# A change to a kernel

A Trainium2 kernel in raw Bass for eight cores. Each change is traced through the code before it is run; then its result is given, and at the end why.

## The inputs

From the reference program:

~~~python
D_MODEL = 1024
BATCH = 4
SEQ = 4096
DEPTH = 2
N_MIXERS = 2
MLSTM_HEADS = 4
MLSTM_DQK = D_MODEL // (2 * MLSTM_HEADS)
MLSTM_DV = D_MODEL // MLSTM_HEADS
MLSTM_QK = MLSTM_HEADS * MLSTM_DQK
MLSTM_V = MLSTM_HEADS * MLSTM_DV
MLSTM_IN = 2 * MLSTM_QK + 2 * MLSTM_V + 2 * MLSTM_HEADS
CHUNK = 64
SCONV_WIDTH = D_MODEL
CONV_K = 3
D_FF = 2816
EPS = 1e-6
def setup_inputs(seed: int = 0) -> dict:
    key = jax.random.key(seed)
    ks = jax.random.split(key, 24)
    f32 = jnp.float32
    def nrm(k, shape, scale):
        return jax.random.normal(k, shape, f32) * scale
    def gain(k, shape):
        return 1.0 + 0.02 * jax.random.normal(k, shape, f32)
    b_i = 0.1 * jax.random.normal(ks[3], (MLSTM_HEADS,), f32)
    b_f = 3.0 + 0.5 * jax.random.normal(ks[4], (MLSTM_HEADS,), f32)
    return {
        "x": jax.random.normal(ks[0], (BATCH, SEQ, D_MODEL), f32),
        "l0_norm_mix": gain(ks[1], (D_MODEL,)),
        "l0_mlstm_w_in": nrm(ks[2], (D_MODEL, MLSTM_IN), D_MODEL ** -0.5),
        "l0_mlstm_b_gates": jnp.concatenate([b_i, b_f]),
        "l0_mlstm_head_norm": gain(ks[5], (MLSTM_HEADS, MLSTM_DV)),
        "l0_mlstm_w_out": nrm(ks[6], (MLSTM_V, D_MODEL), MLSTM_V ** -0.5),
        "l0_norm_ffn": gain(ks[7], (D_MODEL,)),
        "l0_ffn_w_up": nrm(ks[8], (D_MODEL, 2 * D_FF), D_MODEL ** -0.5),
        "l0_ffn_conv_w": nrm(ks[9], (CONV_K, 2 * D_FF), CONV_K ** -0.5),
        "l0_ffn_conv_b": nrm(ks[10], (2 * D_FF,), 0.02),
        "l0_ffn_w_down": nrm(ks[11], (D_FF, D_MODEL), D_FF ** -0.5),
        "l1_norm_mix": gain(ks[12], (D_MODEL,)),
        "l1_sconv_w_in": nrm(ks[13], (D_MODEL, 3 * SCONV_WIDTH), D_MODEL ** -0.5),
        "l1_sconv_conv_w": nrm(ks[14], (CONV_K, SCONV_WIDTH), CONV_K ** -0.5),
        "l1_sconv_conv_b": nrm(ks[15], (SCONV_WIDTH,), 0.02),
        "l1_sconv_w_out": nrm(ks[16], (SCONV_WIDTH, D_MODEL), SCONV_WIDTH ** -0.5),
        "l1_norm_ffn": gain(ks[17], (D_MODEL,)),
        "l1_ffn_w_up": nrm(ks[18], (D_MODEL, 2 * D_FF), D_MODEL ** -0.5),
        "l1_ffn_conv_w": nrm(ks[19], (CONV_K, 2 * D_FF), CONV_K ** -0.5),
        "l1_ffn_conv_b": nrm(ks[20], (2 * D_FF,), 0.02),
        "l1_ffn_w_down": nrm(ks[21], (D_FF, D_MODEL), D_FF ** -0.5),
        "final_norm": gain(ks[22], (D_MODEL,)),
    }
~~~

## The kernel

This version passes the check below. Parts that the changes do not touch are left out, as marked.

~~~python
import math
import numpy as np
from contextlib import ExitStack
import concourse.bass as bass
import concourse.mybir as mybir
from concourse.bass_utils import run_bass_kernel_spmd
F32 = mybir.dt.float32
BF16 = mybir.dt.bfloat16
AF = mybir.ActivationFunctionType
ALU = mybir.AluOpType
NCORES = 8
D = 1024
KC = 8
NTOK = 2048
HALO = 8
XW = HALO + NTOK
NPC = 16
NPRE = NPC * 128
PAD = 120
DFF = 2816
NFB = 22
EPS = 1e-6
SLOT = 18432
FFN_GROUPS = [[(0, 4), (4, 10), (10, 16), (16, 22)], [(0, 6), (6, 11), (11, 16), (16, 22)]]
SC_GROUPS = [(0, 4), (4, 8)]
TILES = [(4, 415), (415, 826), (826, 1237), (1237, 1648), (1648, 2056)]
XB = 413
V_G = 0
V_FC = 40
V_SC = V_FC + 352
V_HN = V_SC + 32
V_BG = V_HN + 8
V_FLAG = V_BG + 8
V_PM = V_FLAG + 1
NV = V_PM + 1
class Instr:
    __slots__ = ("eng", "fn", "deps", "is_dma", "sem", "semval", "semkey", "lbl", "cost", "prio", "glue", "table", "nbytes",
                 "left", "users", "ready", "end", "pos", "rank", "signals", "sigval", "waits", "known", "seq")
class Prog:
    ENGS = ("pe", "act", "dve", "pool", "sp")
    HOP = 0.2
    STICK = 60
    def __init__(self, nc, stack):
# ... lines 44 to 53 left out
        self.alias = {}
        self.boost = 0
    def _sem(self, name):
        return self.stack.enter_context(self.nc.semaphore(name))
    def add(self, eng, fn, reads=(), writes=(), dma_sem=None, cost=0.2, glue=False, table=None, nbytes=0, after=()):
        ins = Instr()
        ins.eng, ins.fn, ins.is_dma, ins.semkey = eng, fn, dma_sem is not None, dma_sem
        ins.sem, ins.semval, ins.lbl, ins.cost, ins.table, ins.nbytes = None, 0, self.lbl, cost, table, nbytes
        ins.prio, ins.glue = len(self.all) - self.boost, None
        extra = []
        for k in writes:
# ... lines 65 to 96 left out
        for k in writes:
            self.last_w[k] = ins
            self.readers[k] = []
        if glue:
            self.all[-1].glue = ins
        self.all.append(ins)
        return ins
    def order(self):
        glued = set(id(i.glue) for i in self.all if i.glue is not None)
        for i in self.all:
            i.left, i.users, i.ready, i.end, i.pos = len(i.deps), [], 0.0, None, -1
# ... lines 108 to 117 left out
        def offer(i):
            if id(i) not in glued:
                wait[i.eng].append(i)
                soon[i.eng] = min(soon[i.eng], i.ready)
# ... lines 122 to 128 left out
        while n < total:
# ... lines 130 to 145 left out
            i = min(c, key=lambda x: (x.prio, x.seq))
            if e == "act" and i.table not in (None, table):
                same = [x for x in c if x.table in (None, table) and x.prio < i.prio + self.STICK]
                if same:
                    i = min(same, key=lambda x: (x.prio, x.seq))
            c.remove(i)
            while i is not None:
                t = max(free[e], i.ready)
                if e == "act" and i.table is not None and i.table != table:
                    t += 1.3 if table is not None else 0.0
                    table = i.table
# ... lines 157 to 166 left out
                for u in i.users:
                    u.left -= 1
                    hop = self.HOP if (u.eng != e or i.is_dma) else (0.0 if e == "pe" else 0.1)
                    at = i.end + hop
                    if i.is_dma and u.is_dma and u.semkey == i.semkey:
                        at = t + i.cost
                    u.ready = max(u.ready, at)
                    if u.left == 0:
                        offer(u)
                i = i.glue
                if i is not None:
                    assert i.left == 0 and i.eng == e
        self.lists = lists
        self.span = max(i.end for i in self.all)
    def sync(self):
# ... lines 182 to 184 left out
        for i in sorted(self.all, key=lambda x: x.rank):
            k = know[i.eng]
            need = {}
            for d in i.deps:
                if d.is_dma:
                    if i.is_dma and d.semkey == i.semkey:
                        continue
                    key, v = ("d", d.semkey), d.semval
                else:
                    if d.eng == i.eng and not i.is_dma:
                        if i.eng == "pe" or i.pos - d.pos > 100000:
                            continue
# ... lines 197 to 200 left out
            for key, (v, d) in sorted(need.items(), key=lambda x: -x[1][1].rank):
# ... lines 202 to 204 left out
                if not d.is_dma:
                    d.signals = True
                for kk, vv in d.known.items():
                    if k.get(kk, 0) < vv:
# ... lines 209 to 245 left out
            def _(h):
                run("pe", h)
            @block.scalar
            def _(h):
                run("act", h)
            @block.vector
            def _(h):
                run("dve", h)
            @block.gpsimd
            def _(h):
                run("pool", h)
            @block.sync
            def _(h):
                run("sp", h)
CUTS = sorted(set([0, 2, XW] + [264 + 256 * i for i in range(8)] + [a for a, _ in TILES]))
def xkeys(c0, c1, kcs=range(KC)):
    return ["X%d_%d" % (a, kc) for a, b in zip(CUTS[:-1], CUTS[1:]) if a < c1 and b > c0 for kc in kcs]
def build_program():
    nc = bass.Bass("TRN2", target_bir_lowering=False)
    dt_in = lambda n, s: nc.dram_tensor(n, s, F32, kind="ExternalInput").ap()
# ... lines 266 to 276 left out
    y = nc.dram_tensor("y", [D, NTOK], F32, kind="ExternalOutput").ap()
    kview = lambda w: w.rearrange("(kc p) n -> p kc n", p=128)
    with ExitStack() as st:
        P = Prog(nc, st)
        sb = lambda n, s, d: st.enter_context(nc.sbuf_tensor(n, s, d))
        X = sb("X", [128, KC, XW], F32)
        RA = sb("RA", [128, 2 * SLOT], BF16)
        CX = sb("CX", [128, 5 * KC * XB], BF16)
        NSC = 8960
        SC = sb("SC", [128, NSC], F32)
# ... lines 287 to 290 left out
        banks = [st.enter_context(nc.psum_tensor("B%d" % i, [128, 512], F32)) for i in range(8)]
# ... lines 292 to 297 left out
        def free(ap):
            return math.prod(ap.shape[1:])
        def MM(out, lhsT, rhs, start, stop, reads, writes, cost=None):
            P.add("pe", lambda e: e.matmul(out, lhsT=lhsT, rhs=rhs, start=start, stop=stop), reads, writes,
                  cost=cost or max(0.026, free(out) / 2400.0))
        def TR(out, in_, reads, writes):
            P.add("pe", lambda e: e.transpose(out, in_, ident), list(reads) + ["cb"], writes, cost=0.056)
        def ACT(out, in_, func, reads, writes, scale=None, bias=None, accum_out=None, glue=False):
            kw = {}
            if scale is not None:
                kw["scale"] = scale
            if bias is not None:
                kw["bias"] = bias
            if accum_out is not None:
                kw["accum_out"] = accum_out
            table = {AF.Exp: "e", AF.Ln: "e", AF.Silu: "s"}.get(func)
            cost = 0.2 + 0.0008 * free(out) + (0.2 if accum_out is not None else 0.0) + (0.16 if func == AF.Identity else 0.0)
            P.add("act", lambda e: e.activation(out=out, in_=in_, func=func, **kw), reads, writes, cost=cost, table=table, glue=glue)
        def TT(out, in0, in1, op, reads, writes, eng="dve"):
            cost = 0.15 + 0.0011 * free(out) if eng == "dve" else 0.1 + 0.0021 * free(out)
            P.add(eng, lambda e: e.tensor_tensor(out=out, in0=in0, in1=in1, op=op), reads, writes, cost=cost)
        def TS(out, in0, s1, op0, reads, writes, s2=None, op1=None):
            cost = 0.16 + 0.0007 * free(out)
            if op1 is None:
                P.add("dve", lambda e: e.tensor_scalar(out=out, in0=in0, scalar1=s1, scalar2=None, op0=op0), reads, writes, cost=cost)
            else:
                P.add("dve", lambda e: e.tensor_scalar(out=out, in0=in0, scalar1=s1, scalar2=s2, op0=op0, op1=op1), reads, writes, cost=cost)
        def STT(out, in0, scalar, in1, op0, op1, reads, writes):
            P.add("dve", lambda e: e.scalar_tensor_tensor(out=out, in0=in0, scalar=scalar, in1=in1, op0=op0, op1=op1), reads, writes,
                  cost=0.16 + 0.0012 * free(out))
        def CP(out, in_, reads, writes):
            P.add("dve", lambda e: e.tensor_copy(out=out, in_=in_), reads, writes, cost=0.15 + 0.0011 * free(out))
        def DMA(eng, out, in_, reads, writes, sem, after=()):
            P.add(eng, lambda e: e.dma_start(out=out, in_=in_), reads, writes, dma_sem=sem, after=after, cost=0.1 if eng == "sp" else 0.9,
                  nbytes=128 * free(out) * (4 if eng == "sp" else 2))
        def MEMSET(eng, ap, v, writes):
            P.add(eng, lambda e: e.memset(ap, v), [], writes)
        class Bump:
            def __init__(self, lo, hi):
                self.o, self.hi = lo, hi
            def f(self, n):
                n = (n + 1) // 2 * 2
                assert self.o + n <= self.hi, (self.o, n, self.hi)
                ap = SC[:, self.o:self.o + n]
                self.o += n
                return ap
            def b(self, n):
                m = (n + 3) // 4 * 2
                assert self.o + m <= self.hi, (self.o, m, self.hi)
                ap = SC[:, self.o:self.o + m].bitcast(BF16)
                self.o += m
                return ap[:, 0:n]
        def k3(ap, k):
            return ap.rearrange("p (k n) -> p k n", k=k)
        def bcl(ap, k, w):
            return ap.unsqueeze(2).to_broadcast([128, k, w])
        def bcm(ap, k, w):
            return ap.unsqueeze(1).to_broadcast([128, k, w])
# ... lines 356 to 366 left out
        UW = [384, 256]
# ... lines 368 to 398 left out
        XH = 1032
        xt = [X[:, i // 2, XH:XW].bitcast(BF16)[:, 1024 * (i % 2):1024 * (i % 2) + 1024] for i in range(NPC)]
        pkw = [CX[:, 6608 + 512 * i:6608 + 512 * (i + 1)] for i in range(NPC)]
        NXT = 4
        xT = [k3(ring[:, 1024 * i:1024 * (i + 1)], KC) for i in range(NXT)]
        ZT = [odd[:, 512 * i:512 * (i + 1)] for i in range(8)]
# ... lines 405 to 419 left out
        def load_xt(m):
            out = X[:, m, XH:XW].bitcast(BF16).rearrange("p (c d) -> p c d", c=2)
            DMA("pool", out, xp[256 * m:256 * (m + 1), :].rearrange("(c p) d -> p c d", p=128), [], ["xt%d" % m], "xt%d" % m)
# ... lines 423 to 425 left out
        NU = len(units)
        chunks = [(U, lc) for U in range(NU) for lc in units[U]["lcs"]]
        NCH = len(chunks)
        def load_x(U):
            c0, n = units[U]["c0"], units[U]["n"]
            DMA("sp", X[:, :, c0:c0 + n], xmv[:, :, c0:c0 + n], [] if U > 1 else ["xt%d" % (4 - 2 * U)], xkeys(c0, c0 + n), "xld%d" % U,
                after=xt_keys if c0 >= XH else ())
# ... lines 433 to 449 left out
        LNS = math.log(128.0 ** 0.5)
        def pre_load(j):
            P.lbl = "pre_load(%d)" % j
            s, i, q = psm[j % 4], NPC - 1 - j, j % 4
            ACT(pjunk[j % 2], xt[i], AF.Square, ["xt%d" % (i // 2)], ["pj%d" % (j % 2), "pss%d" % q], scale=1.0 / 32.0, accum_out=s["ss"][:, 0:1])
            ACT(s["lm"][:, 0:1], s["ss"][:, 0:1], AF.Ln, ["pss%d" % q], ["plm%d" % q], bias=EPS)
            ACT(s["rs"][:, 0:1], s["lm"][:, 0:1], AF.Exp, ["plm%d" % q], ["prs%d" % q], scale=-0.5)
            ACT(rq[:, i:i + 1], s["lm"][:, 0:1], AF.Exp, ["plm%d" % q], ["rq%d" % i], scale=0.5)
        def pre_T(j):
            P.lbl = "pre_T(%d)" % j
            i, p = NPC - 1 - j, j % NXT
            bk = 2 + j % 2
            for kc in range(KC):
                TR(bankbf[bk][:, kc * 128:(kc + 1) * 128], xt[i][:, kc * 128:(kc + 1) * 128], ["xt%d" % (i // 2)], ["B%d" % bk])
            TT(xT[p], k3(bankbf[bk][:, 0:1024], KC), bcl(vec[:, V_G:V_G + KC], KC, 128), ALU.mult, ["B%d" % bk, "vec"], ["xT%d" % p])
        def pre_GK(j):
            P.lbl = "pre_GK(%d)" % j
            p, s, q = j % NXT, psm[j % 4], j % 4
            bk = 4 + j % 3
            for kc in range(KC):
                MM(banks[7][:, 0:8], xT[p][:, kc, :], Wg[:, kc, :], kc == 0, kc == KC - 1, ["xT%d" % p, "w_g"], ["B7"])
            for kc in range(KC):
                MM(banks[bk][:], xT[p][:, kc, :], Wqk[:, kc, 512:1024], kc == 0, kc == KC - 1, ["xT%d" % p, "w_k%d" % (kc // 4)], ["B%d" % bk])
            STT(s["gl"], banks[7][:, 0:8], s["rs"][:, 0:1], vec[:, V_BG:V_BG + 8], ALU.mult, ALU.add, ["B7", "vec", "prs%d" % q], ["pgl%d" % q])
            ACT(s["e4"], s["gl"][:, 4:8], AF.Exp, ["pgl%d" % q], ["pe4%d" % q], scale=-1.0)
            ACT(s["l4"], s["e4"], AF.Ln, ["pe4%d" % q], ["pl4%d" % q], bias=1.0)
        def pre_w(j):
            P.lbl = "pre_w(%d)" % j
            i, s, q = NPC - 1 - j, psm[j % 4], j % 4
            bk = 4 + j % 3
            MM(banks[7][:, 8:12], trir, s["l4"], True, False, ["cf", "pl4%d" % q], ["B7"])
            MM(banks[7][:, 8:12], ones_f, lacc, False, True, ["cf", "lacc"], ["B7"])
            STT(s["A"], s["gl"][:, 0:4], s["lm"][:, 0:1], banks[7][:, 8:12], ALU.subtract, ALU.subtract, ["pgl%d" % q, "plm%d" % q, "B7"], ["pA%d" % q])
            TT(lacc, lacc, s["l4"], ALU.add, ["lacc", "pl4%d" % q], ["lacc"])
            ACT(s["w"], s["A"], AF.Exp, ["pA%d" % q], ["pw%d" % q])
            TT(k3(pkw[i], 4), k3(banks[bk][:], 4), bcl(s["w"], 4, 128), ALU.mult, ["B%d" % bk, "pw%d" % q], ["pkw%d" % i])
        for j in range(NPC + 2):
# ... lines 487 to 493 left out
        BOOST = 150
        bgq = []
        def tick(k=1):
            while k > 0 and bgq:
                bgq.pop(0)()
                k -= 1
        def norm_unit(U):
            g = units[U]
            c0, n, off, pr = g["c0"], g["n"], g["off"], U % 2
            def sq(kc):
                def f():
                    P.lbl = "normU_sq(%d)" % U
                    xin, xk, b2 = X[:, kc, c0:c0 + n], xkeys(c0, c0 + n, [kc]), kc % 2
                    if kc == 0:
                        TT(uacc[:, 0:n], xin, xin, ALU.mult, xk, ["uacc"], eng="pool")
                        return
                    TT(usq[b2][:, 0:n], xin, xin, ALU.mult, xk, ["usq%d" % b2], eng="pool")
                    o, ok = (uacc, "uacc") if kc < KC - 1 else (usq[b2], "usq%d" % b2)
                    TT(o[:, 0:n], uacc[:, 0:n], usq[b2][:, 0:n], ALU.add, ["uacc", "usq%d" % b2], [ok], eng="pool")
                return f
            def mm():
                P.lbl = "normU_mm(%d)" % U
                bk = fbank()
                MM(banks[bk][:, 0:n], invd_bf[:], usq[1][:, 0:n], True, True, ["usq1", "invd"], ["B%d" % bk])
                ACT(rstd[:, 0:n], banks[bk][:, 0:n], AF.Ln, ["B%d" % bk], ["rstd"], bias=EPS)
                ACT(rstd[:, 0:n], rstd[:, 0:n], AF.Exp, ["rstd"], ["rstd"], scale=-0.5)
            def ap(kc):
                def f():
                    P.lbl = "normU_ap(%d)" % U
                    STT(xn[pr][:, kc, off:off + n], X[:, kc, c0:c0 + n], vec[:, V_G + kc:V_G + kc + 1], rstd[:, 0:n],
                        ALU.mult, ALU.mult, xkeys(c0, c0 + n, [kc]) + ["rstd", "vec"], ["xn%d_%d" % (pr, kc)])
                return f
# ... lines 526 to 528 left out
        def fbank():
            b = fcnt[0] % nfb[0]
            fcnt[0] += 1
            return b
        def blocks(U):
            g = units[U]
            if U == 0:
                return [[b] for b in range(8)], g["n"], g["off"]
            return [[2 * b, 2 * b + 1] for b in range(4)], g["n"], 0
        def proj_mm(bk, W, base, blist, n, src, wkeys, skeys):
            for x_, blk in enumerate(blist):
                for kc in range(KC):
                    MM(banks[bk][:, x_ * n:(x_ + 1) * n], W[:, kc, base + blk * 128:base + (blk + 1) * 128], src(kc),
                       kc == 0, kc == KC - 1, wkeys + [skeys % kc], ["B%d" % bk])
        def QK(U, gi):
            def f():
                P.lbl = "QK(%d,%d)" % (U, gi)
                bl, n, off = blocks(U)
                b = bl[gi]
                pr = U % 2
                bk = fbank()
                isk = b[0] >= 4
                proj_mm(bk, Wqk, 0, b, n, lambda kc: xn[pr][:, kc, off:off + n], ["w_k0", "w_k1"] if isk else ["w_q"], "xn%d_%%d" % pr)
                t = kT if isk else qT
                h0 = b[0] % 4
                dst = t[pr][:, h0:h0 + len(b), off:off + n]
                ACT(dst, k3(banks[bk][:, 0:len(b) * n], len(b)), AF.Copy, ["B%d" % bk], [("kT%d_%d" if isk else "qT%d_%d") % (pr, h0 + x_) for x_ in range(len(b))])
                tick()
            return f
        def OG(U, gi):
            def f():
                P.lbl = "OG(%d,%d)" % (U, gi)
                bl, n, off = blocks(U)
                b = bl[gi]
                pr = U % 2
                bk = fbank()
                w = len(b) * n
                t = ogt[gi % 2][:, 0:w]
                tk = "ogt%d" % (gi % 2)
                proj_mm(bk, Wo, 0, b, n, lambda kc: xn[pr][:, kc, off:off + n], ["slot1a"], "xn%d_%%d" % pr)
                ACT(t, banks[bk][:, 0:w], AF.Exp, ["B%d" % bk], [tk], scale=-1.0)
                ACT(t, t, AF.Ln, [tk], [tk], bias=1.0)
                ACT(t, t, AF.Exp, [tk], [tk], scale=-1.0)
                for x_, vb in enumerate(b):
                    TS(og[pr][:, vb, off:off + n], t[:, x_ * n:(x_ + 1) * n], vec[:, V_HN + vb:V_HN + vb + 1], ALU.mult, [tk, "vec"], ["og%d_%d" % (pr, vb)])
                tick()
            return f
        def WO(U, gi):
            def f():
                P.lbl = "WO(%d,%d)" % (U, gi)
                bl, n, off = blocks(U)
                b = bl[gi]
                pr = U % 2
                c0 = units[U]["c0"]
                bk = fbank() if U < NU - 1 else 4 + gi % 3
                proj_mm(bk, Wout, 0, b, n, lambda kc: hs[pr][:, kc, off:off + n], ["slot1b"], "hs%d" % pr + "%.0s")
                dst = X[:, b[0]:b[0] + len(b), c0:c0 + n]
                xk = xkeys(c0, c0 + n, b)
                TT(dst, dst, k3(banks[bk][:, 0:len(b) * n], len(b)), ALU.add, ["B%d" % bk] + xk, xk)
                tick()
            return f
        CFK = ["Cf%d" % h for h in range(4)]
        def G(c):
            P.lbl = "G(%d)" % c
            U, lc = chunks[c]
            pr, cp = U % 2, c % 2
            sm = small[cp]
            for kc in range(KC):
                MM(banks[7][:, 256:264], xn[pr][:, kc, lc:lc + 128], Wg[:, kc, :], kc == 0, kc == KC - 1, ["xn%d_%d" % (pr, kc), "w_g"], ["B7"])
            TT(sm["gl"], banks[7][:, 256:264], vec[:, V_BG:V_BG + 8], ALU.add, ["B7", "vec"], ["gl%d" % cp])
            ACT(sm["e4"], sm["gl"][:, 4:8], AF.Exp, ["gl%d" % cp], ["e4%d" % cp], scale=-1.0)
            ACT(sm["l4"], sm["e4"], AF.Ln, ["e4%d" % cp], ["l4%d" % cp], bias=1.0)
            if c == 0:
                TS(sm["l4"], sm["l4"], vec[:, V_PM:V_PM + 1], ALU.mult, ["l4%d" % cp, "vec"], ["l4%d" % cp])
        def CS(c):
            P.lbl = "CS(%d)" % c
            cp = c % 2
            sm = small[cp]
            A = sm["A"]
            MM(banks[7][:, 264:268], tri, sm["l4"], True, True, ["cf", "l4%d" % cp], ["B7"])
            MM(banks[7][:, 268:272], ones_f, sm["l4"], True, True, ["cf", "l4%d" % cp], ["B7"])
            TT(A[:, 0:4], sm["gl"][:, 0:4], banks[7][:, 264:268], ALU.add, ["gl%d" % cp, "B7"], ["A%d" % cp])
            TS(A[:, 4:8], banks[7][:, 264:268], -1.0, ALU.mult, ["B7"], ["A%d" % cp], s2=-LNS, op1=ALU.add)
            TS(A[:, 8:12], banks[7][:, 268:272], -1.0, ALU.mult, ["B7"], ["A%d" % cp])
            ACT(sm["E"], A, AF.Exp, ["A%d" % cp], ["E%d" % cp])
            CP(sm["eb"], sm["E"][:, 0:4], ["E%d" % cp], ["eb%d" % cp])
        def V(c, half):
            P.lbl = "V(%d,%d)" % (c, half)
            U, lc = chunks[c]
            pr, cp = U % 2, c % 2
            bk = fbank()
            for kc in range(KC):
                MM(banks[bk][:], xn[pr][:, kc, lc:lc + 128], Wv[:, kc, 512 * half:512 + 512 * half], kc == 0, kc == KC - 1,
                   ["xn%d_%d" % (pr, kc), "w_v"], ["B%d" % bk])
            TT(k3(Vs[cp][:, 512 * half:512 * half + 512], 2), k3(banks[bk][:], 2), bcl(small[cp]["E"][:, 2 * half:2 * half + 2], 2, 256),
               ALU.mult, ["B%d" % bk, "E%d" % cp], ["v%d_%d" % (cp, half)])
            tick()
        def KT(c):
            P.lbl = "KT(%d)" % c
            U, lc = chunks[c]
            pr, cp = U % 2, c % 2
            for h in range(4):
                TR(bankbf[7][:, h * 128:(h + 1) * 128], kT[pr][:, h, lc:lc + 128], ["kT%d_%d" % (pr, h)], ["B7"])
            TT(k3(kwt[cp], 4), k3(bankbf[7][:, 0:512], 4), bcl(small[cp]["E"][:, 8:12], 4, 128), ALU.mult, ["B7", "E%d" % cp], ["kw%d" % cp])
        def S(c):
            P.lbl = "S(%d)" % c
            U, lc = chunks[c]
            pr, cp = U % 2, c % 2
            for h in range(4):
                MM(banks[3][:, h * 128:(h + 1) * 128], kT[pr][:, h, lc:lc + 128], qT[pr][:, h, lc:lc + 128], True, True,
                   ["kT%d_%d" % (pr, h), "qT%d_%d" % (pr, h)], ["B3"])
            TT(k3(SmT[cp], 4), k3(banks[3][:], 4), bcm(maskc, 4, 128), ALU.mult, ["B3", "cb"], ["SmT%d" % cp])
        def NUM(c):
# ... lines 642 to 644 left out
            for h in range(4):
                bk = 4 + h // 2
                o = banks[bk][:, (h % 2) * 256:(h % 2) * 256 + 256]
                MM(o, SmT[cp][:, h * 128:(h + 1) * 128], Vs[cp][:, h * 256:(h + 1) * 256], True, False,
                   ["SmT%d" % cp, "v%d_%d" % (cp, h // 2)], ["B%d" % bk])
                MM(o, qT[pr][:, h, lc:lc + 128], C_bf[:, h * 256:(h + 1) * 256], False, True, ["qT%d_%d" % (pr, h), "Cbf"], ["B%d" % bk])
            for h in range(4):
                o = banks[7][:, 272 + h:273 + h]
                MM(o, SmT[cp][:, h * 128:(h + 1) * 128], small[cp]["eb"][:, h:h + 1], True, False, ["SmT%d" % cp, "eb%d" % cp], ["B7"])
                MM(o, qT[pr][:, h, lc:lc + 128], n_bf[:, h:h + 1], False, True, ["qT%d_%d" % (pr, h), "nbf"], ["B7"])
        def SSQ(c):
            P.lbl = "SSQ(%d)" % c
# ... lines 657 to 663 left out
            for h in range(4):
                bk = 4 + h // 2
                ACT(junk, banks[bk][:, (h % 2) * 256:(h % 2) * 256 + 256], AF.Square, ["B%d" % bk, "d2"], ["junk", "ssr%d" % cp],
                    scale=d2[:, h:h + 1], accum_out=sm["ssr"][:, h:h + 1])
        def SCL(c):
            P.lbl = "SCL(%d)" % c
            cp = c % 2
            sm = small[cp]
            ACT(scl, sm["ssr"], AF.Ln, ["ssr%d" % cp], ["scl"], scale=1.0 / 256.0, bias=EPS)
            ACT(scl, scl, AF.Exp, ["scl"], ["scl"], scale=-0.5)
            TT(scl, scl, d2, ALU.mult, ["scl", "d2"], ["scl"])
        def HST(c):
            P.lbl = "HST(%d)" % c
            cp = c % 2
            for h in range(4):
                bk = 4 + h // 2
                ACT(hst[cp][:, h * 256:(h + 1) * 256], banks[bk][:, (h % 2) * 256:(h % 2) * 256 + 256], AF.Copy,
                    ["B%d" % bk, "scl"], ["hst%d_%d" % (cp, h)], scale=scl[:, h:h + 1])
        def DC(c):
            P.lbl = "DC(%d)" % c
            cp = c % 2
            E = small[cp]["E"]
            bks = [6, fbank()]
            for h in range(4):
                bk = bks[h // 2]
                MM(banks[bk][:, (h % 2) * 256:(h % 2 + 1) * 256], kwt[cp][:, h * 128:(h + 1) * 128], Vs[cp][:, h * 256:(h + 1) * 256], True, True,
                   ["kw%d" % cp, "v%d_%d" % (cp, h // 2)], ["B%d" % bk])
            for h in range(4):
# ... lines 692 to 694 left out
        def CB(c):
            P.lbl = "CB(%d)" % c
            ACT(C_bf, C_f, AF.Copy, CFK, ["Cbf"])
        def NN(c):
            P.lbl = "NN(%d)" % c
            cp = c % 2
            for h in range(4):
                MM(banks[7][:, 276 + h:277 + h], kwt[cp][:, h * 128:(h + 1) * 128], small[cp]["eb"][:, h:h + 1], True, True,
                   ["kw%d" % cp, "eb%d" % cp], ["B7"])
        def NU_(c):
            P.lbl = "NU(%d)" % c
            cp = c % 2
            TT(n_f, n_f, small[cp]["E"][:, 8:12], ALU.mult, ["nf", "E%d" % cp], ["nf"])
            TT(n_f, n_f, banks[7][:, 276:280], ALU.add, ["nf", "B7"], ["nf"])
            CP(n_bf, n_f, ["nf"], ["nbf"])
        def HT(c):
            P.lbl = "HT(%d)" % c
            U, lc = chunks[c]
            pr, cp = U % 2, c % 2
            for vb in range(8):
                TR(bankbf[3][:, vb * 128:(vb + 1) * 128], hst[cp][:, vb * 128:(vb + 1) * 128], ["hst%d_%d" % (cp, vb // 2)], ["B3"])
            TT(hs[pr][:, :, lc:lc + 128], k3(bankbf[3][:, 0:1024], 8), og[pr][:, :, lc:lc + 128], ALU.mult, ["B3"] + ["og%d_%d" % (pr, vb) for vb in range(8)], ["hs%d" % pr])
        bgq += sum(norm_unit(0), [])
        for fb in range(KC):
            bk = fbank()
            P.lbl = "Z(%d)" % fb
            for j in range(NPC):
                i = NPC - 1 - j
                MM(banks[bk][:], xt[i][:, fb * 128:(fb + 1) * 128], pkw[i], j == 0, j == NPC - 1, ["xt%d" % (i // 2), "pkw%d" % i], ["B%d" % bk])
                if j % 8 == 7:
                    tick()
            P.lbl = "Zev(%d)" % fb
            ACT(ZT[fb], banks[bk][:], AF.Copy, ["B%d" % bk, "vec"], ["ZT%d" % fb], scale=vec[:, V_G + fb:V_G + fb + 1])
        P.lbl = "pre_n"
        for h in range(4):
            for j in range(NPC):
                i = NPC - 1 - j
                MM(banks[6][:, h:h + 1], pkw[i][:, h * 128:(h + 1) * 128], rq[:, i:i + 1], j == 0, j == NPC - 1, ["pkw%d" % i, "rq%d" % i], ["B6"])
        CP(n_f, banks[6][:, 0:4], ["B6"], ["nf"])
        CP(n_bf, n_f, ["nf"], ["nbf"])
        tick(99)
        for gi in range(4, 8):
            QK(0, gi)()
        G(0)
        CS(0)
        P.lbl = "pre_C"
        for h in range(4):
            bk = 4 + h // 2
            for fb in range(KC):
                MM(banks[bk][:, (h % 2) * 256:(h % 2) * 256 + 256], ZT[fb][:, h * 128:(h + 1) * 128],
                   Wv[:, fb, h * 256:(h + 1) * 256], fb == 0, fb == KC - 1, ["ZT%d" % fb, "w_v"], ["B%d" % bk])
        for b in range(2):
            CP(C_f[:, b * 512:(b + 1) * 512], banks[4 + b][:], ["B%d" % (4 + b)], CFK[2 * b:2 * b + 2])
        ACT(C_bf, C_f, AF.Copy, CFK, ["Cbf"])
        for U in range(2, NU):
            load_x(U)
        bgq += sum(norm_unit(1), [])
        for gi in range(4):
            QK(0, gi)()
        V(0, 0)
        V(0, 1)
        KT(0)
        S(0)
        G(1)
        tick(99)
        fill = {0: [OG(0, i) for i in range(8)], 1: [QK(1, i) for i in range(4)], 2: [OG(1, i) for i in range(4)]}
        c = 3
        for U in range(1, NU):
            wo = [WO(U - 1, i) for i in range(len(blocks(U - 1)[0]))]
            qk = [QK(U + 1, i) for i in range(4)] if U + 1 < NU else []
            ogs = [OG(U + 1, i) for i in range(4)] if U + 1 < NU else []
            hw = len(wo) // 2
            for s_, (big, ws) in enumerate(((qk, wo[:hw]), (ogs, wo[hw:]))):
                lst = []
                bq, wq_ = list(big), list(ws)
                while bq or wq_:
                    if bq:
                        lst.append(bq.pop(0))
                    if wq_:
                        lst.append(wq_.pop(0))
                    if bq:
                        lst.append(bq.pop(0))
                fill[c] = lst
                c += 1
        assert c == NCH
        XN = [k3(CX[:, k * KC * XB:(k + 1) * KC * XB], KC) for k in range(5)]
        nx = dict(sq=None, rstd=None)
        def norm_tile(k, gcol, xnkeys, final=False):
            a, b = TILES[k]
            if final:
                a = max(a, HALO)
            elif k == 0:
                a -= 2
            n = b - a
            off = 0 if (k == 0 or final) else 2
            sq2, rst, acc = nx["sq"], nx["rstd"], nx["acc"]
            tail = final and k == 4
            last = KC - 1
            wide, wkey = (banks[nx["bank"]()], "B%d" % nx["bank"]()) if nx["act"] else (rst, "nrstd")
            def step(kc):
                def f():
                    P.lbl = "normT_sq(%d)" % k
                    xin, xk = X[:, kc, a:b], xkeys(a, b, [kc])
                    b2 = kc % len(sq2)
                    o, ok = (acc, "nacc") if kc == 0 and not tail else (sq2[b2], "nsq%d" % b2)
                    if nx["act"]:
                        ACT(o[:, 0:n], xin, AF.Square, xk, [ok])
                    else:
                        TT(o[:, 0:n], xin, xin, ALU.mult, xk, [ok], eng="pool")
                    if tail:
                        MM(banks[nx["bank"]()][:, 0:n], invd_bf[:], o[:, 0:n], kc == 0, kc == KC - 1, [ok, "invd"], ["B%d" % nx["bank"]()])
                    elif 0 < kc <= last:
                        o, ok = (acc, "nacc") if kc < last else (sq2[b2], "nsq%d" % b2)
                        TT(o[:, 0:n], acc[:, 0:n], sq2[b2][:, 0:n], ALU.add, ["nacc", "nsq%d" % b2], [ok], eng="pool")
                return f
            def fin():
                P.lbl = "normT_r(%d)" % k
                bk = nx["bank"]()
                b2 = last % len(sq2)
                if not tail:
                    MM(banks[bk][:, 0:n], invd_bf[:], sq2[b2][:, 0:n], True, True, ["nsq%d" % b2, "invd"], ["B%d" % bk])
                if nx["act"]:
                    B = banks[bk][:, 0:n]
                    hold = ["sg%d" % ((upc[0] - 1) % 2)] if final and k == 3 else []
                    ACT(B, B, AF.Ln, ["B%d" % bk] + hold, ["B%d" % bk], bias=EPS)
                    if final:
                        ACT(rst[:, 0:n], B, AF.Exp, ["B%d" % bk], ["nrstd"], scale=-0.5, glue=True)
                    ACT(B, B, AF.Exp, ["B%d" % bk], ["B%d" % bk], scale=-0.5, glue=True)
                    return
                ACT(rst[:, 0:n], banks[bk][:, 0:n], AF.Ln, ["B%d" % bk], ["nrstd"], bias=EPS)
                ACT(rst[:, 0:n], rst[:, 0:n], AF.Exp, ["nrstd"], ["nrstd"], scale=-0.5, glue=True)
            def scale(kc):
                P.lbl = "normT_sc(%d)" % k
                ACT(X[:, kc, a:b], X[:, kc, a:b], AF.Copy, xkeys(a, b, [kc]) + ["vec"], xkeys(a, b, [kc]), scale=vec[:, gcol + kc:gcol + kc + 1])
            def ap(kc):
                def f():
                    P.lbl = "normT_ap(%d)" % k
                    rk = xkeys(a, b, [kc])
                    if final and kc % 3 == 1:
                        TT(X[:, kc, a:b], X[:, kc, a:b], rst[:, 0:n], ALU.mult, rk + ["nrstd"], rk, eng="pool")
                        return
                    if final:
                        o, wk = X[:, kc, a:b], rk
                    else:
                        o, wk = XN[k][:, kc, off:off + n], ["XN%d_%d" % (k, kc)] + xnkeys
                    STT(o, X[:, kc, a:b], vec[:, gcol + kc:gcol + kc + 1], wide[:, 0:n], ALU.mult, ALU.mult, rk + [wkey, "vec"], wk)
                return f
            def halo():
                P.lbl = "normT_halo(%d)" % k
                CP(XN[k][:, :, 0:2], XN[k - 1][:, :, XB - 2:XB], ["XN%d_%d" % (k - 1, kc) for kc in range(KC)],
                   ["XN%d_%d" % (k, kc) for kc in range(KC)] + xnkeys)
            def out(kc0, kc1):
                def f():
                    P.lbl = "out(%d)" % k
                    yv = kview(y)
                    DMA("sp", yv[:, kc0:kc1, a - HALO:b - HALO], X[:, kc0:kc1, a:b], xkeys(a, b, range(kc0, kc1)), [], "yout")
                return f
            post = [ap(kc) for kc in range(KC)]
            pre = [step(kc) for kc in range(KC)]
            if final:
                for kc in (1, 4, 7):
                    pre.append(lambda kc=kc: scale(kc))
                post = post[0:4] + [out(0, 4)] + post[4:6] + [out(4, 6)] + post[6:8] + [out(6, 8)] if tail else post + [out(0, 8)]
            elif k > 0:
                post.insert(0, halo)
            return pre, fin, post
        bx = Bump(bm.o, NSC)
        nx["sq"] = [bx.b(416) for _ in range(2)]
        nx["rstd"] = bx.f(414)
        nx["acc"] = bx.f(414)
        nx["bank"] = lambda: 6
        nx["act"] = False
        TW = 414
        def carve(block, old, items):
            o = 0
            for name, n in items:
                P.alias[name] = list(old)
                yield block[:, o:o + n]
                o += n
        qk0 = ["%s0_%d" % (t_, h) for t_ in ("qT", "kT") for h in range(4)]
        ag, av, sg = [None, None], [None, None], [None, None]
        H = [[None] * 6 for _ in range(2)]
        a_, b_, c_, d_ = [x.bitcast(F32) for x in carve(even, qk0, [("ag0", 2 * TW), ("av0", 2 * TW), ("ag1", 2 * TW), ("-", 416)])]
        ag[0], av[0], ag[1] = a_, b_, c_
        sg[0] = d_.bitcast(BF16)
        P.alias["sg0"] = list(qk0)
        a_, b_, c_ = carve(ring[:, 2048:4096], ["ogt0", "ogt1"], [("av1", 2 * TW), ("sg1", 416), ("nsq2", 416)])
        av[1] = a_.bitcast(F32)
        sg[1] = b_
        nsq2 = c_
        cfb = C_f.bitcast(BF16)
        H[0][0:4] = carve(cfb, CFK, [("H0_%d" % j, 416) for j in range(4)])
        H[1][0:4] = carve(odd[:, 2048:4096], ["v1_0", "v1_1", "kw1", "SmT1"], [("H1_%d" % j, 416) for j in range(4)])
        H[0][4], H[0][5], H[1][4], H[1][5] = carve(ring[:, 0:2048], ["hs1"], [("H%d_%d" % (i, j), 416) for i in range(2) for j in (4, 5)])
        held = {}
        def norm_early(k, keys):
            pre, fin, held[k] = norm_tile(k, V_G + 8, keys)
            bgq.extend(pre + [fin])
        phases = [("ffn", 0, FFN_GROUPS[0]), ("sconv", 1, SC_GROUPS), ("ffn", 1, FFN_GROUPS[1])]
        seqg = [(pi, gi) for pi, ph in enumerate(phases) for gi in range(len(ph[2]))]
        gidx = {pg: i for i, pg in enumerate(seqg)}
        W = {}
        SKEYS1 = ["slot1a", "slot1b"] + ["hst%d_%d" % (i, h) for i in range(2) for h in range(4)]
        def load_w(i, ups=True, downs=True):
            pi, gi = seqg[i]
            kind, layer, grp = phases[pi]
            b0, b1 = grp[gi]
            nb = b1 - b0
            s = slot[i % 2]
            P.lbl = "load_w(%d)" % i
            sk = [[], SKEYS1, ["wu0", "wd0", "w_g", "v0_0", "v0_1", "SmT0"]][i] if i < 3 else ["wu%d" % (i - 2), "wd%d" % (i - 2)]
            npart = 2 if kind == "ffn" else 3
            src = kview(w_up[layer]) if kind == "ffn" else kview(w1_in)
            stride = DFF if kind == "ffn" else D
            aps = []
            for part in range(npart if ups else 0):
                ap = k3(s[:, part * KC * nb * 128:(part + 1) * KC * nb * 128], KC)
                DMA("pool", ap, src[:, :, part * stride + b0 * 128:part * stride + b1 * 128], [], ["wu%d" % i], "slot%du" % (i % 2),
                    after=sk if i else ["w_q", "w_k0", "w_k1"])
                aps.append(ap)
            if ups:
                W[i] = dict(parts=aps, nb=nb, b0=b0)
            if not downs:
                return
            d_ap = k3(s[:, npart * KC * nb * 128:npart * KC * nb * 128 + nb * 1024], nb)
            dsrc = w_dn[layer] if kind == "ffn" else w1_out
            DMA("pool", d_ap, dsrc[b0 * 128:b1 * 128, :].rearrange("(j p) n -> p j n", p=128), [], ["wd%d" % i], "slot%dd" % (i % 2), after=sk if i else ["w_v"])
            W[i]["down"] = d_ap
        for c in range(NCH):
            U, lc = chunks[c]
            nxt = c + 1 if c + 1 < NCH else None
            fl = list(fill.get(c, []))
            def F(k=1):
                for _ in range(k):
                    if fl:
                        fl.pop(0)()
            last_in_U = lc == units[U]["lcs"][-1]
            if lc == units[U]["lcs"][-2] and U + 2 < NU:
                nu_pre, nu_ap = norm_unit(U + 2)
                bgq += nu_pre
            if last_in_U and U + 2 < NU:
                bgq += nu_ap
            if c == 14:
# ... lines 938 to 943 left out
            if c == 16:
                bgq.extend(held[1])
                norm_early(2, ["og0_%d" % vb for vb in range(8)])
                bgq.extend(held[2])
            P.boost = BOOST
            if nxt is not None:
                NN(c)
            NUM(c)
            SSQ(c)
            if nxt is not None:
                NU_(c)
                DC(c)
            P.boost = 0
            F()
            tick()
            P.boost = BOOST
            if nxt is not None:
                CS(nxt)
            SCL(c)
            HST(c)
            if nxt is not None:
                CB(c)
            P.boost = 0
            F()
            tick()
            if nxt is not None:
                P.boost = BOOST // 2
                V(nxt, 0)
                V(nxt, 1)
                P.boost = 0
                if c == 15:
                    load_w(0, ups=False)
            if c == 0:
                F(99)
            P.boost = BOOST
            HT(c)
            P.boost = 0
            tick()
            P.boost = BOOST
            if nxt is not None:
                if c + 2 < NCH:
                    KT(nxt)
            P.boost = 0
            F()
            P.boost = BOOST
            if nxt is not None:
                S(nxt)
            P.boost = 0
            tick()
            P.boost = BOOST
            if c + 2 < NCH:
                G(c + 2)
            P.boost = 0
            F(99)
            if last_in_U:
# ... lines 999 to 1005 left out
        preq, postq, dnq = [], [], []
        def utick():
            if postq:
                postq.pop(0)()
            if preq and not dnq:
                preq.pop(0)()
        def start_norm(k, gcol, final=False, keys=()):
            pre, fin, post = norm_tile(k, gcol, list(keys), final)
            def fin2():
                fin()
                postq.extend(post)
            def lastf():
                pre[-1]()
                dnq.append(fin2)
            preq.extend(pre[:-1] + [lastf])
        upc = [0]
        dnc = [0]
        def up(i, k, mid=None):
# ... lines 1024 to 1035 left out
            for j in range(w["nb"]):
# ... lines 1037 to 1039 left out
                for q in order:
# ... lines 1041 to 1049 left out
                    if kind == "ffn":
# ... lines 1051 to 1057 left out
                        bn = "B%d" % bk
                        ACT(dst[:, 0:no], pb[:, 2:n], AF.Identity, [bn, "vec"], [nm], scale=wc[2], bias=bc)
                        if q == 1:
                            ACT(sg[par][:, 0:no], ag[par][:, 0:no], AF.Silu, ["ag%d" % par], ["sg%d" % par])
# ... lines 1062 to 1065 left out
                    elif q == 1:
                        ACT(ag[par][:, 0:n], banks[bk][:, 0:n], AF.Copy, ["B%d" % bk], ["ag%d" % par])
                    elif q == 2:
                        wc = [vec[:, V_SC + blk * 3 + t:V_SC + blk * 3 + t + 1] for t in range(3)]
                        bc = vec[:, V_SC + 24 + blk:V_SC + 24 + blk + 1]
                        cx, ck, yy, yk = ag[par], "ag%d" % par, av[par], "av%d" % par
                        TT(cx[:, 0:n], cx[:, 0:n], banks[bk][:, 0:n], ALU.mult, [ck, "B%d" % bk], [ck])
                        ACT(yy[:, 0:no], cx[:, 2:n], AF.Identity, [ck, "vec"], [yk], scale=wc[2], bias=bc)
                        STT(yy[:, 0:no], cx[:, 1:n - 1], wc[1], yy[:, 0:no], ALU.mult, ALU.add, [ck, "vec", yk], [yk])
                        STT(yy[:, 0:no], cx[:, 0:n - 2], wc[0], yy[:, 0:no], ALU.mult, ALU.add, [ck, "vec", yk], [yk])
                    else:
                        TT(hb[j][:, 0:no], av[par][:, 0:no], banks[bk][:, 2:n], ALU.mult, ["av%d" % par, "B%d" % bk], [hkey % j])
                    utick()
                if mid and j == 1:
                    mid()
                if kind == "sconv":
                    for _ in range(2):
                        if pend:
                            pend.pop(0)()
            return dl
        ubank = [0]
        pend = []
        def down_list(i, k):
            pi, gi = seqg[i]
            kind, layer, grp = phases[pi]
            o0, o1 = TILES[k]
            no = o1 - o0
            hp = (i * 5 + k) % 2
            hb, hkey = H[hp], "H%d" % hp + "_%d"
            dbk = [4, 5, 6] if kind == "ffn" else [5, 6]
            if i == len(seqg) - 1 and k > 2:
                dbk = [4, 5, 6, 0, 1, 2, 3]
            out = []
            for dc in range(8):
                def f(dc=dc):
                    w = W[i]
                    P.lbl = "down(%d,%d)" % (i, k)
                    bk = dbk[dnc[0] % len(dbk)]
                    dnc[0] += 1
                    for j in range(w["nb"]):
                        MM(banks[bk][:, 0:no], w["down"][:, j, dc * 128:(dc + 1) * 128], hb[j][:, 0:no], j == 0, j == w["nb"] - 1,
                           ["wd%d" % i, hkey % j], ["B%d" % bk])
                    xk = xkeys(o0, o1, [dc])
                    TT(X[:, dc, o0:o1], X[:, dc, o0:o1], banks[bk][:, 0:no], ALU.add, ["B%d" % bk] + xk, xk)
                out.append(f)
            return out
        nx["bank"] = lambda: 7
        nx["act"] = True
        nx["sq"] = nx["sq"] + [nsq2]
        GC = [V_G + 8, V_G + 16, V_G + 24, V_G + 32]
        start_norm(3, GC[0], keys=["og1_%d" % vb for vb in range(8)] + ["hs0"])
        steps = [(i, k) for i in range(len(seqg)) for k in range(5)]
        def after_down(i, k):
            pi, gi = seqg[i]
            if gi == len(phases[pi][2]) - 1:
                if pi == 0 and k == 0:
                    P.lbl = "flag"
                    TS(X[:, :, 0:HALO], X[:, :, 0:HALO], vec[:, V_FLAG:V_FLAG + 1], ALU.mult, xkeys(0, HALO) + ["vec"], xkeys(0, HALO))
                start_norm(k, GC[pi + 1], final=(pi == 2))
            if k == 4 and i + 2 < len(seqg):
                load_w(i + 2)
        prev = None
        for si, (i, k) in enumerate(steps):
            kind = phases[seqg[i][0]][0]
            if si == 1:
                start_norm(4, GC[0], keys=["hs0", "Cbf", "kw0"])
            def finish():
                for f in prevdl:
                    f()
                after_down(*prev)
            early = si == len(steps) - 1
            dl = up(i, k, finish if early else None)
            while pend:
                pend.pop(0)()
            if prev is not None and not early:
                finish()
            for q in (postq, preq, dnq):
                while q:
                    q.pop(0)()
            prev, prevdl = (i, k), dl
            if kind == "sconv":
                nxt_kind = phases[seqg[steps[si + 1][0]][0]][0] if si + 1 < len(steps) else None
                if nxt_kind == "sconv":
                    pend.extend(dl)
                    prevdl = []
        for f in prevdl:
            f()
            utick()
        while preq or dnq or postq:
            utick()
            while dnq:
                dnq.pop(0)()
        pre, fin, post = norm_tile(4, GC[3], [], True)
        for f in pre:
            f()
        fin()
        for f in post:
            f()
        P.emit(final_waits=["yout"])
    nc._knames = P.names
    return nc
def make_consts():
    s = np.arange(128)
    tri = (s[:, None] <= s[None, :]).astype(np.float32)
    trir = (s[:, None] > s[None, :]).astype(np.float32)
    cf = np.concatenate([tri, trir, np.ones((128, 128), np.float32)], axis=1)
    cb = np.concatenate([np.eye(128, dtype=np.float32), tri], axis=1)
    return np.ascontiguousarray(cf), np.ascontiguousarray(cb)
def make_vec(inp, half):
    v = np.zeros((128, NV), np.float32)
    def fm(a, nblk):
        return np.asarray(a, np.float32).reshape(nblk, 128).T
    for i, nm in enumerate(["l0_norm_mix", "l0_norm_ffn", "l1_norm_mix", "l1_norm_ffn", "final_norm"]):
        v[:, V_G + 8 * i:V_G + 8 * i + 8] = fm(inp[nm], 8)
    for l in range(2):
        base = V_FC + l * 176
        cw = np.asarray(inp["l0_ffn_conv_w"] if l == 0 else inp["l1_ffn_conv_w"], np.float32)
        v[:, base:base + 132] = cw.reshape(3, 44, 128).transpose(2, 1, 0).reshape(128, 132)
        v[:, base + 132:base + 176] = fm(inp["l0_ffn_conv_b"] if l == 0 else inp["l1_ffn_conv_b"], 44)
    cw = np.asarray(inp["l1_sconv_conv_w"], np.float32)
    v[:, V_SC:V_SC + 24] = cw.reshape(3, 8, 128).transpose(2, 1, 0).reshape(128, 24)
    v[:, V_SC + 24:V_SC + 32] = fm(inp["l1_sconv_conv_b"], 8)
    v[:, V_HN:V_HN + 8] = fm(np.asarray(inp["l0_mlstm_head_norm"], np.float32).reshape(-1), 8)
    v[:, V_BG:V_BG + 8] = np.asarray(inp["l0_mlstm_b_gates"], np.float32)[None, :]
    v[:, V_FLAG] = float(half)
    v[PAD:, V_PM] = 1.0
    return v
_CACHE = {}
def kernel(**inputs):
    if "nc" not in _CACHE:
        _CACHE["nc"] = build_program()
    nc = _CACHE["nc"]
    x = np.asarray(inputs["x"], np.float32)
    cf, cb = make_consts()
    wnames = ["l0_w_in", "l0_w_out", "l0_w_up", "l0_w_down", "l1_w_in", "l1_w_out", "l1_w_up", "l1_w_down"]
    src = {"l0_w_in": "l0_mlstm_w_in", "l0_w_out": "l0_mlstm_w_out", "l0_w_up": "l0_ffn_w_up", "l0_w_down": "l0_ffn_w_down",
           "l1_w_in": "l1_sconv_w_in", "l1_w_out": "l1_sconv_w_out", "l1_w_up": "l1_ffn_w_up", "l1_w_down": "l1_ffn_w_down"}
    wts = {k: np.ascontiguousarray(np.asarray(inputs[src[k]], np.float32)) for k in wnames}
    in_maps = []
    for c in range(NCORES):
        b, half = c // 2, c % 2
        xm = np.zeros((D, XW), np.float32)
        xp = np.zeros((NPRE, D), np.float32)
        if half == 0:
            xm[:, HALO:] = x[b, 0:NTOK].T
        else:
            xm[:, :] = x[b, NTOK - HALO:2 * NTOK].T
            xp[HALO:, :] = x[b, 0:NTOK - HALO]
        m = dict(xm=np.ascontiguousarray(xm), xp=np.ascontiguousarray(xp), vec=make_vec(inputs, half), cf=cf, cb=cb)
        m.update(wts)
        in_maps.append(m)
    res = run_bass_kernel_spmd(nc, in_maps, core_ids=list(range(NCORES)))
    out = np.empty((4, 2 * NTOK, D), np.float32)
    for c in range(NCORES):
        b, half = c // 2, c % 2
        out[b, half * NTOK:(half + 1) * NTOK, :] = np.asarray(res.results[c]["y"]).T
    return out
~~~

## The check

Each version is built for the chip and then run in the instruction-level simulator with its race detector on. The run must end, and the outputs must be finite and agree with the reference within bounds. A version can fail by a data race, a semaphore race, a deadlock, NaN or inf, wrong values, a read of memory that it has not written, or a refusal by the build. The simulator fills memory that was never written with NaN and refuses most reads of bytes that still belong to an earlier tile. The race detector takes semaphore waits and drains, with what follows from them, as order. Queue order serves between TensorE's matmuls and transposes, except in the row-tile case below; on another engine it does not order a compute instruction's write after an earlier compute instruction's read, whatever the distance. It also counts as data races, when nothing orders them, two engines on one PSUM bank and 32-partition quadrant, reads included; two matmuls from different row tiles of one tiling mode into one bank and quadrant; and two Pool instructions in which different Q7 cores both read or both write the same 16 partitions, the cores being counted from each operand's start partition. A wait on an engine's compute instruction covers its earlier compute instructions. Most reads of SBUF or PSUM bytes last written under another tensor's name are refused, padding included.

## Change 1, to the kernel above

~~~diff
--- before.py
+++ after.py
@@ -779,6 +779,7 @@
         assert c == NCH
         XN = [k3(CX[:, k * KC * XB:(k + 1) * KC * XB], KC) for k in range(5)]
         nx = dict(sq=None, rstd=None)
+        POOLK = (0, 2, 4)
         def norm_tile(k, gcol, xnkeys, final=False):
             a, b = TILES[k]
             if final:
@@ -817,9 +818,9 @@
                     B = banks[bk][:, 0:n]
                     hold = ["sg%d" % ((upc[0] - 1) % 2)] if final and k == 3 else []
                     ACT(B, B, AF.Ln, ["B%d" % bk] + hold, ["B%d" % bk], bias=EPS)
+                    ACT(B, B, AF.Exp, ["B%d" % bk], ["B%d" % bk], scale=-0.5, glue=True)
                     if final:
-                        ACT(rst[:, 0:n], B, AF.Exp, ["B%d" % bk], ["nrstd"], scale=-0.5, glue=True)
-                    ACT(B, B, AF.Exp, ["B%d" % bk], ["B%d" % bk], scale=-0.5, glue=True)
+                        ACT(rst[:, 0:n], B, AF.Copy, ["B%d" % bk], ["nrstd"], glue=True)
                     return
                 ACT(rst[:, 0:n], banks[bk][:, 0:n], AF.Ln, ["B%d" % bk], ["nrstd"], bias=EPS)
                 ACT(rst[:, 0:n], rst[:, 0:n], AF.Exp, ["nrstd"], ["nrstd"], scale=-0.5, glue=True)
@@ -830,7 +831,7 @@
                 def f():
                     P.lbl = "normT_ap(%d)" % k
                     rk = xkeys(a, b, [kc])
-                    if final and kc % 3 == 1:
+                    if final and kc in POOLK:
                         TT(X[:, kc, a:b], X[:, kc, a:b], rst[:, 0:n], ALU.mult, rk + ["nrstd"], rk, eng="pool")
                         return
                     if final:
@@ -852,9 +853,9 @@
             post = [ap(kc) for kc in range(KC)]
             pre = [step(kc) for kc in range(KC)]
             if final:
-                for kc in (1, 4, 7):
+                for kc in POOLK:
                     pre.append(lambda kc=kc: scale(kc))
-                post = post[0:4] + [out(0, 4)] + post[4:6] + [out(4, 6)] + post[6:8] + [out(6, 8)] if tail else post + [out(0, 8)]
+                post = sum([post[q:q + 2] + [out(q, q + 2)] for q in range(0, KC, 2)], []) if k == 4 else post + [out(0, 8)]
             elif k > 0:
                 post.insert(0, halo)
             return pre, fin, post
@@ -1148,14 +1149,16 @@
                 if nxt_kind == "sconv":
                     pend.extend(dl)
                     prevdl = []
+        P.boost = 400
         for f in prevdl:
             f()
-            utick()
+        P.boost = 0
         while preq or dnq or postq:
             utick()
             while dnq:
                 dnq.pop(0)()
         pre, fin, post = norm_tile(4, GC[3], [], True)
+        P.boost = 400
         for f in pre:
             f()
         fin()
~~~

### Trace

**Step 1. Hunks in order.**
- H1: adds `POOLK = (0, 2, 4)`.
- H2: in `fin` (act branch) the in-place Exp on `B` moves ahead; `rst` is now an `AF.Copy` of `B`. Touches bank 7 (`nx["bank"] = lambda: 7`), keys `B7`, `nrstd`, the glue chain.
- H3: final `ap(kc)` goes to Pool for kc 0, 2, 4 instead of 1, 4, 7. Touches `X[:, kc, a:b]`, `rst`.
- H4: `scale(kc)` runs for kc 0, 2, 4; for `k == 4` the stores become four pairs. Touches `y`, semaphore `yout`.
- H5: `P.boost = 400` around the last down list; `utick()` removed from that loop. Touches banks `dbk`, `X`.
- H6: `P.boost = 400` for the final norm of tile 4.

**Step 2. Unseen lines.** The dependency construction in `add`, parts of `order` and `sync`, and `emit`/`run` are left out; the trace uses the printed keys and printed rules only.

**Step 3. H2, values.** Before: `B = ln(ms + EPS)`, `rst = exp(-0.5 B)`, `B = exp(-0.5 B)`. After: `B = ln(ms + EPS)`, `B = exp(-0.5 B)`, `rst = Copy(B)`. Is `rst` still the reciprocal root? The Copy reads `B` after the Exp and has no scale; `bx.f(414)` is a slice of the F32 tensor `SC`, so `rst` holds the same fp32 values as `B`. With `final` false the sequence is Ln, Exp in both versions.

**Step 4. H2, legality.** The Copy runs on ScalarE, reads PSUM in fp32 and writes SBUF in fp32. The Trainium skill, "PSUM — Partial Sum Buffer", gives ScalarE read access and 4-byte writes, which also covers the in-place fp32 Exp. Widths: final tile 0 has `a = max(4, 8) = 8`, n = 407; tiles 1 to 3 have n = 411; tile 4 has n = 2056 − 1648 = 408. All fit 414 columns of `rst` and 512 of the bank.

**Step 5. H2, same-engine order.** The Copy reads what the Exp just wrote on the same queue. Is it waited for? The Exp writes `"B7"`, the Copy reads `"B7"`. In `sync`, a same-engine dependency is skipped only when `i.eng == "pe" or i.pos - d.pos > 100000`; here the engine is `act` and the distance is 1, so the dependency enters `need`. The old write-after-read (Exp into `B` after the Exp into `rst`) disappears with the swap.

**Step 6. H2, bank conflict.** Before, the last ScalarE access to bank 7 was the in-place Exp, a write, and the VectorE `STT` reading `wide = banks[7]` depended on it through `wkey = "B7"`. Now the last ScalarE access is `ACT(rst[:, 0:n], B, AF.Copy, ["B7"], ["nrstd"])`, which lists `B7` only as a read. The `STT` for kc 1 lists `rk + [wkey, "vec"]` as reads. By read-after-write alone it waits for the Exp, and could run beside the Copy: two engines reading one bank and quadrant, a race under the check. Does `add` order readers of a bank key? Those lines are left out, so the printed code is tested for a pair that needs it. In the FFN branch of `up`, `ACT(dst, pb[:, 2:n], AF.Identity, [bn, "vec"], [nm])` is followed by unseen lines that update `dst`, ordered by `nm`: no evidence. In `NUM`/`CS`/`KT`/`G`, bank 7 readers are all VectorE. Bank 6: `HST` and `SSQ` use banks 4, 5 on ScalarE only. In `pre_C`, banks 4, 5 are read by VectorE only. In the old `fin`, the order "rst first, in-place write last" makes every VectorE reader wait behind both ScalarE reads. No printed passing pair has two engines reading one bank without a write between them.

**Step 7. Does another key close it?** VectorE `STT` for kc 1, 3, 5, 6, 7 reads `xkeys(a, b, [kc])`, `B7`, `vec`, and writes `xkeys`. Its X predecessors: the down `TT` (VectorE), the `Square` reader (ScalarE, before the Ln). `scale(kc)` is only for kc 0, 2, 4 and precedes `fin` in program order; its position on the queue does not order the other kc. `nrstd` is read only by the Pool `TT`. The xkeys are per kc, so the Pool op on kc 0 (which waits for the Copy) shares no key with the `STT` on kc 1. At the boundary keys: `TILES` starts are in `CUTS`, so tiles do not share keys. `glue=True` only fixes the position on the ScalarE list; it creates no wait on VectorE. The wait of the `STT` is on the Exp's signal, which covers earlier ScalarE instructions, not the later Copy. First instance: final tile 0, step (i = 9, k = 1), `after_down(9, 0)` → `start_norm(0, GC[3], final=True)`; Copy reads `banks[7][:, 0:407]`, `STT` kc 1 reads the same 407 columns on all 128 partitions. The skill page above states that a ScalarE read with a VectorE read on one bank and quadrant collides. On the printed lines nothing orders them.

**Step 8. H2, glue assertion.** `assert i.left == 0 and i.eng == e` on the Copy: it depends on the Exp and, writing `nrstd`, on Pool readers of the previous tile. The old glued Exp into `rst` had those same dependencies, one slot earlier. The Pool readers are now `post[0]`, `post[2]`, `post[4]`, with inputs from `scale` and the Copy. The next tile's Ln needs the matmul into B7, which waits for all previous `STT` readers, and outside the tail needs Pool adds. For tile 4 (`tail`) no Pool adds intervene; the matmul for kc 0 waits on tile 3's five `STT`s, then seven more accumulations needing tile 4's down results follow. Tile 3's three Pool ops (about 1 µs each) have no boosted Pool rival. A build assertion is possible but not shown.

**Step 9. H3/H4, coverage.** Gain: kc 0, 2, 4 get `scale` then Pool `X * rst`; the others get both in the `STT`. `scale` is appended after all `step(kc)`, so the squares read unscaled X, ordered by the xkeys. Pool operands are SBUF, starting at partition 0, so each core keeps its partitions. Stores for k = 4: (0,2), (2,4), (4,6), (6,8), each after its two `ap`; `k == 4` under `final` equals `tail`. One more DMA on `yout`, waited only by `final_waits=["yout"]`.

**Step 10. H5/H6.** At the last step `finish` runs in `mid`, and `for q in (postq, preq, dnq)` drains; `fin2` refills `postq` with tile 3's post. These now trace after down(9,4), still before `norm_tile(4, ...)`, by the `while` loop. Down uses banks 0 to 6 and X columns 1648+, disjoint from tile 3 and bank 7. Boost changes only `prio`; engine lists come from a readiness simulation, so no cycle forms. `upc[0]` is unchanged for `hold`.

**Step 11. Weighing.** Values, shapes and stores close. The open fault is step 7: ScalarE Copy and VectorE `STT` both read bank 7 with no printed key ordering them, at every final tile, first at tile 0. It is independent of schedule unless the unseen part of `add` serializes bank readers across engines. The glue assertion of step 8 would come earlier but is only possible. The forecast is a data race on PSUM bank 7.

Verdict before the run: it fails with a data race (chance of passing: 36 in 100).

### Result

The version failed with a data race.

~~~text
PsumBankConflict: PSUM bank conflict (core 0): DVE READ(B7) and the earlier Activation READ(B7) both use PSUM bank 7, partitions 0-31, and nothing orders them: the earlier instruction is Activation instruction #1348 and engine DVE is only synchronized with Activation instructions through #1347.
Prior Instruction I-14035 : ACT Activation out=[dt.float32@SC_set+7962:[[8960, 128], [1, 407]]] in=[dt.float32@B7_set:[[512, 128], [1, 407]], 0, 1, 0] func=ActivationFunctionType.Copy  update:S[e_act]++1
Current Instruction I-18249 : DVE TensorScalarPtr out=[dt.float32@X_set+2064:[[16448, 128], [1, 407]]] in=[dt.float32@X_set+2064:[[16448, 128], [1, 407]], dt.float32@vecs_set+33:[[442, 128], [1, 1]], dt.float32@B7_set:[[512, 128], [1, 407]]] op0=AluOpType.mult reverse0=False op1=AluOpType.mult reverse1=False apply_transpose=False is_tensor_scalar_addr=False is_scalar_tensor_tensor=True is_tensor_tensor_scan=False negate_second_output=False 
~~~

## Trying a fix

Step 7 found this fault. Activation #1348 is the `AF.Copy` (407 columns into SC_set+7962), #1347 likely the glued Exp. The DVE read is the `STT` of kc 1: X_set+2064 = 2056 + 8, vecs_set+33 = `V_G + 32 + 1`. Making the Copy also claim bank 7 orders every reader.

~~~diff
--- before.py
+++ after.py
@@ -821,5 +821,5 @@
                     ACT(B, B, AF.Exp, ["B%d" % bk], ["B%d" % bk], scale=-0.5, glue=True)
                     if final:
-                        ACT(rst[:, 0:n], B, AF.Copy, ["B%d" % bk], ["nrstd"], glue=True)
+                        ACT(rst[:, 0:n], B, AF.Copy, ["B%d" % bk], ["nrstd", "B%d" % bk], glue=True)
                     return
                 ACT(rst[:, 0:n], banks[bk][:, 0:n], AF.Ln, ["B%d" % bk], ["nrstd"], bias=EPS)
~~~

The Copy becomes the last writer of key `B7`, so each final `STT` waits for it, and the next matmul into bank 7 is ordered after both. The Copy already depended on the Exp, so the glue assertion gains no new predecessor. Operands and values stay the same. The remaining risk is a shifted schedule that trips that assertion, or a later fault in the final stores or the boosted tail that the first race hid; both look small. Chance of passing: 89 in 100.

The patched version passed the check.

The run confirms that the one added write key ends the conflict and that no further fault shows in the simulator; the version was not run on a chip. The patch cures the fault: the `STT`s now wait for the Copy, as readers on two engines of one bank and quadrant must. It gives up only the overlap of Copy and `STT`, and keeps every hunk. The boosts and paired stores passed along with it.

## Why change 1 failed

The rule is in the check and in the Trainium skill, "PSUM — Partial Sum Buffer": two engines may not access one bank and quadrant at once, reads included.

Before the change the in-place Exp was ScalarE's last access to the bank, and the wait of an `STT` on it also covered the earlier read into `rst`.

By the skill page a chip is harmed when the reads overlap: `PSUM_COLLISION`, status 1004, mostly wrong read data (not run).

The trace in hindsight. Step 7 decided it, naming the two instructions, the bank, the tile and the width; step 6 found the lost protection. Steps 6 and 11 rested on the left-out lines of `add`; the message settles that no order was placed between these two readers of `B7`, and the patched version shows that a write key places one. Step 8's glue assertion did not fire, since both versions built and ran. Step 10's account of when `postq` refills rested partly on left-out lines of `up`. The patched version keeps `POOLK`, the paired stores and the boosts, which supports steps 9 and 10 in the simulator only.

To carry over. When instructions on a PSUM bank are reordered under key-based dependency tracking, find one engine's last access to the bank before another engine takes over in the same quadrant, and check that the other engine's first access is ordered after it. A trailing read-only access on ScalarE is not covered by a VectorE reader's wait on the last writer.
